# A change to a kernel

A Trainium2 kernel in raw Bass for eight cores. Each change is traced through the code before it is run; then its result is given, and at the end why.

## The inputs

From the reference program:

~~~python
D_MODEL = 1024
BATCH = 1
SEQ = 1024
DEPTH = 1
CHUNK = 64
PLE_DIM = 256
EPS = 1e-6
ATT_HEADS = 16
ATT_KV_HEADS = 4
ATT_HEAD_DIM = 64
WINDOW = 128
WINDOW_CHUNKS = WINDOW // CHUNK
REL_BUCKETS = 32
REL_MAX_DIST = 128
SSM_D_INNER = 2 * D_MODEL
SSM_HEAD_DIM = 64
SSM_HEADS = SSM_D_INNER // SSM_HEAD_DIM
SSM_GROUPS = 4
SSM_STATE = 128
SSM_CONV = 4
SSM_CONV_DIM = SSM_D_INNER + 2 * SSM_GROUPS * SSM_STATE
PEER_HEADS = 8
PEER_N_KEYS = 128
PEER_EXPERTS = PEER_N_KEYS * PEER_N_KEYS
PEER_TOPK = 16
PEER_QUERY_DIM = 256
PEER_HALF = PEER_QUERY_DIM // 2
PEER_TOKEN_BLOCK = 128
ATT_Q_W = ATT_HEADS * ATT_HEAD_DIM
ATT_KV_W = ATT_KV_HEADS * ATT_HEAD_DIM
IN_SPLITS = (ATT_Q_W, ATT_KV_W, ATT_KV_W, SSM_D_INNER, SSM_CONV_DIM, SSM_HEADS, D_MODEL, D_MODEL)
IN_WIDTH = sum(IN_SPLITS)
kernel_name = "hybrid_swa_ssd_peer_block"
~~~

The reference program's inputs, by name, type and shape, before any split over the cores:

~~~text
x: float32 [1, 1024, 1024]
p: float32 [1, 1, 1024, 256]
norm_mix_g: float32 [1, 1024]
w_in: float32 [1, 1024, 8736]
q_norm_g: float32 [1, 64]
k_norm_g: float32 [1, 64]
attn_sinks: float32 [1, 16]
rel_bias: float32 [32, 16]
conv_w: float32 [1, 4, 3072]
conv_b: float32 [1, 3072]
dt_bias: float32 [1, 32]
a_log: float32 [1, 32]
d_skip: float32 [1, 32]
ssm_norm_g: float32 [1, 2048]
w_o_attn: float32 [1, 1024, 1024]
w_o_ssm: float32 [1, 2048, 1024]
w_out: float32 [1, 1024, 1024]
norm_ffn_g: float32 [1, 1024]
w_peer_q: float32 [1, 1024, 2048]
peer_sub_keys: float32 [1, 8, 2, 128, 128]
peer_u: float32 [1, 16384, 1024]
peer_v: float32 [1, 16384, 1024]
norm_ple_g: float32 [1, 1024]
w_ple_gate: float32 [1, 1024, 1024]
w_ple: float32 [1, 256, 1024]
~~~

## The kernel

This version passes the check below. Parts that the changes do not touch are left out, as marked.

~~~python
import concourse.bass as bass
import concourse.mybir as mybir
from concourse.bass_utils import run_bass_kernel_spmd
from contextlib import ExitStack
import numpy as np
F32 = mybir.dt.float32
F32R = mybir.dt.float32r
U32 = mybir.dt.uint32
ACT = mybir.ActivationFunctionType
ALU = mybir.AluOpType
AX = mybir.AxisListType
CORES = 8
P = 128
T = 1024
HALF = 512
D = 1024
KD = D // P
BLOCKS = T // P
OWN = BLOCKS - 1
EPS = 1e-6
GROUPS = 4
SSM_HEADS = 32
# ... lines 23 to 41 left out
        self.engine, self.semaphore, self.count = engine, semaphore, 0
    def __call__(self, *instructions):
        for instruction in instructions:
# ... lines 45 to 52 left out
def flat(ap):
    return ap.rearrange("p a b -> p (a b)")
class Constants:
    def __init__(self, nc, ctx):
        self.identity, self.later, self.upto, self.ones = (
            ctx.enter_context(nc.sbuf_tensor("const_" + what, [P, P], F32))[:] for what in ("identity", "later", "upto", "ones"))
class Stream:
    PLACES = 4
    def __init__(self, nc, ctx):
        with nc.sbuf_tensor("split_input", [P, 2, KD, T], F32R) as split_input:
# ... lines 63 to 70 left out
    def load(self, engine, weights, c):
        engine.dma_start(flat(self.place(c)), weights[c * P:(c + 1) * P, :]).then_inc(self.arrived[c % self.PLACES], 16)
# ... lines 73 to 76 left out
    def tile(self, c, t, k):
        at = t * D + k * P
        return self.place(c)[:, at // HALF, at % HALF:at % HALF + P]
Q_HEADS, KV_HEADS, HEAD_DIM = 16, 4, 64
HEADS_PER_KV = Q_HEADS // KV_HEADS
HEAD_ORDER = (0, 2, 1, 3)
HALO = 64
KEYS_SEEN = HALO + P
# ... lines 85 to 87 left out
X_AT = 2 * GROUPS
# ... lines 89 to 95 left out
SPLIT_BEHIND = {0: 2, 1: 5, 4: X_AT} | {n - 2: n for n in range(X_AT + 1, CONV_TILES)}
def prefix_phase(nc, a, const, stream, banks, halo_h, rstd_col, y_own, bias, rel_row_dram):
    name = "prefix"
    ctx = Phase(nc)
    with ctx:
        def sb(what, shape, dt=F32):
            return ctx.enter_context(nc.sbuf_tensor(f"{name}_{what}", shape, dt))
        def ps(what, shape):
            return ctx.enter_context(nc.psum_tensor(f"{name}_{what}", shape, F32))
        def sem(what):
            return ctx.semaphore(f"{name}_{what}")
        two = range(2)
        DEPTH = 4
        h_hi, h_lo = stream.split_input[:, 0, :, :], stream.split_input[:, 1, :, :]
        staging = sb("staging", [P, DEPTH, T])
        decay = staging[:, 0:2, :].rearrange("p b (h t) -> p b h t", h=HEADS_PER_GROUP)
# ... lines 112 to 123 stand in the diff
        rstd = sb("rstd", [P, T])
        padded = sb("padded", [P, T + TAPS - 1])
        square_sum = padded[:, 0:T]
# ... lines 127 to 134 stand in the diff
        onehot, rel_row = flat(causal_cb[0:REL_BUCKETS, :, :])[:, 0:REL_COUNT], flat(c_own[0:Q_HEADS, :, :])[:, 0:REL_COUNT]
        state = sb("state", [P, 2, HALF])
        from_state = sb("from_state", [P, HALF])
        skip = sb("skip", [P, 2, P])
        valid = sb("valid", [P, BLOCKS])
        dt_bias, rate, d_skip = (sb(what, [P, SSM_HEADS]) for what in ("dt_bias", "rate", "d_skip"))
        dt = sb("dt", [P, BLOCKS, SSM_HEADS])
        work = [sb(f"work{k}", [P, BLOCKS, SSM_HEADS]) for k in range(4)]
        step = sb("step", [P, BLOCKS, SSM_HEADS])
        after = sb("after", [P, OWN, SSM_HEADS])
        weight = sb("weight", [P, BLOCKS, SSM_HEADS])
        grown = sb("grown", [P, SSM_HEADS])
        odd_banks = ps("odd_banks", [P, 2, HALF])
        turn = ps("turn", [P, 2, HALF])
        small = ps("small", [P, HALF])
        sums = ps("sums", [P, 4, P])
        turn_blocks = turn[:, :, :].rearrange("p a (c k) -> p (a c) k", k=P)
        raw_in = [sem(f"raw_in{b}") for b in range(RAW)]
        a_in = [sem(f"a_in{b}") for b in range(DEPTH)]
        (gain_in, small_in, wdt_in, taps_in, high, low, product, evacuated, convolved, silued, turned, b_kept, skipped,
         a_high, a_low, squared, added, summed, inverted, rooted, root_made, root_spread, rstd_ready, chain,
# ... lines 156 to 162 stand in the diff
                "root_made", "root_spread", "rstd_ready", "chain", "wdt_high", "wdt_split", "dt_made", "dt_rows_ready",
# ... lines 164 to 178 stand in the diff
        @block.sync
        def _(sp):
            def load(n):
                sp.dma_start(w_raw[:, n % RAW, :], a["w_xbc"][n * P:(n + 1) * P, :]).then_inc(raw_in[n % RAW], 16)
            load(0)
            for k in range(KD):
                if k >= DEPTH:
                    sp.wait_ge(a_low, k - DEPTH + 1)
                    sp.wait_ge(squared, k - DEPTH + 1)
                    sp.wait_ge(halo_made, k - DEPTH + 1)
# ... lines 189 to 191 left out
                if k == 1:
                    sp.dma_start(flat(wdt_raw[:]), a["w_dt"]).then_inc(wdt_in, 16)
# ... lines 194 to 200 left out
            sp.wait_ge(rest_used, 1)
# ... lines 202 to 204 left out
                stream.load(sp, a["w_stream"], c)
        @block.gpsimd
        def _(pool):
# ... lines 208 to 214 stand in the diff
            for k in range(KD):
                pool.wait_ge(a_in[k % DEPTH], 16 * (k // DEPTH + 1))
                pool.tensor_scalar(halo_h[:, k, :], staging[:, k % DEPTH, T - HALO_COLS:], gain[:, k:k + 1], None,
                                   ALU.mult).then_inc(halo_made, 1)
                if k == 1:
                    pool.dma_start(taps[:], a["conv"]).then_inc(taps_in, 16)
                    for dst, what in ((dt_bias, "dt_bias"), (rate, "a_log"), (d_skip, "d_skip")):
                        pool.dma_start(dst[:], a[what].partition_broadcast(P)).then_inc(small_in, 16)
                    pool.dma_start(valid[:], a["valid"]).then_inc(small_in, 16)
            pool.wait_ge(row_ready, 1)
# ... lines 225 to 234 stand in the diff
            pool.wait_ge(small_in, 64)
            pool.wait_ge(dt_acted, 1)
            link(pool.tensor_scalar(one_more, small_exp, 1.0, None, ALU.add))
# ... lines 238 to 241 left out
            pool.sem_inc(rounded_ready, 1)
# ... lines 243 to 245 left out
            pool.wait_ge(rounded_inverted, 1)
# ... lines 247 to 258 left out
        def _(pe):
# ... lines 260 to 270 left out
            def multiply_last():
# ... lines 272 to 276 left out
                mm.then_inc(rest_used, 1)
# ... lines 278 to 302 left out
            def sum_squares():
                pe.wait_ge(added, KD - 1)
                for c in range(BLOCKS):
                    mm = pe.matmul(turn[:, 0, c:c + 1], square_sum[:, c * P:(c + 1) * P], const.ones[:, 0:1],
                                   start=True, stop=True)
                mm.then_inc(summed, 1)
            def spread_root():
                pe.wait_ge(root_made, 1)
                for half in two:
                    mm = pe.matmul(turn[:, half, :], const.ones,
                                   diagonal[:, 4 * half:4 * half + 4, :].rearrange("p a b -> p (a b)"),
                                   start=True, stop=True)
                mm.then_inc(root_spread, 1)
            def multiply_dt():
                pe.wait_ge(wdt_split, 1)
# ... lines 318 to 327 stand in the diff
                if is_c(n):
                    pe.wait_ge(raw_in[n % RAW], 16 * (n // RAW + 1))
                    pe.wait_ge(halo_made, KD)
# ... lines 331 to 334 left out
                    return
                pe.wait_ge(low, order(n) + 1)
                for k in range(KD):
# ... lines 338 to 348 stand in the diff
                mm.then_inc(turned, 1)
# ... lines 350 to 357 stand in the diff
                earlier = OWN * SSM_HEADS
                pe.matmul(small[:, 0:earlier], const.later, flat(step[:, 0:OWN, :]), start=True, stop=False)
                pe.matmul(small[:, 0:earlier], const.ones, flat(after[:]), start=False, stop=True)
                pe.matmul(small[:, earlier:earlier + SSM_HEADS], const.upto, step[:, OWN, :],
                          start=True, stop=True).then_inc(steps_summed, 1)
            def multiply_cb():
                pe.wait_ge(silued, X_AT)
                for g in range(GROUPS):
                    mm = pe.matmul(sums[:, g, :], b_own[:, g, :], c_own[:, g, :], start=True, stop=True)
# ... lines 367 to 378 left out
            def sum_tile(j):
# ... lines 380 to 385 left out
                for c in range(OWN):
                    pe.matmul(sums[:, slot, :], b_nat[:, c, g, :], x_scaled[:, j % 2, c, :],
                                   start=(c == 0), stop=(c == OWN - 1))
                pe.wait_ge(decay_ready, 2 * g + 2)
                for h in two:
                    mm = pe.matmul(sums[:, 2 + slot, 64 * h:64 * h + 64],
# ... lines 392 to 394 left out
            def read_state(g):
                pe.wait_ge(state_kept, TILES_PER_GROUP * (g + 1))
                pe.wait_ge(segments_read, min(2 * g + 4, 2 * GROUPS))
                pe.matmul(small[:, :], c_own[:, g, :], state[:, g % 2, :], start=True, stop=True).then_inc(off_made, 1)
            def raise_clock():
                pe.wait_ge(ones_made, 1)
                for _ in range(WARM_UP):
                    pe.matmul(turn[:, 0, 0:P], const.ones, const.ones, start=True, stop=True)
# ... lines 403 to 421 stand in the diff
                elif n == CONV_TILES - 1:
                    multiply_last()
                elif n == CONV_TILES:
                    keys_and_values(0)
                elif n == CONV_TILES + 1:
# ... lines 427 to 431 left out
                if X_AT <= n - 1 < CONV_TILES:
                    turn_tile(n - 1)
                if n == X_AT:
                    sum_steps()
                    multiply_cb()
                if X_AT <= n - 2 < CONV_TILES:
# ... lines 438 to 445 left out
        def _(act):
            def split(n):
# ... lines 448 to 450 left out
                act.activation(w_hi[:, order(n) % 2, :], w_raw[:, n % RAW, :], ACT.Copy).then_inc(high, 1)
            def start():
                split(0)
                act.wait_ge(gain_in, 16)
                for k in range(KD):
                    act.wait_ge(a_in[k % DEPTH], 16 * (k // DEPTH + 1))
                    part, g = staging[:, k % DEPTH, :], gain[:, k:k + 1]
                    act.activation(h_hi[:, k, :], part, ACT.Copy, scale=g).then_inc(a_high, 1)
                    if k >= 3:
                        act.wait_ge(added, k - 2)
                    act.activation(square_sum if k == 0 else square[:, k % 2, :], part, ACT.Square).then_inc(squared, 1)
# ... lines 462 to 478 stand in the diff
                    act.activation(c_own[:, TILES[n][1], :], conv[:, n % 3, 0:P], ACT.Silu).then_inc(silued, 1)
                    return
                tile = conv[:, n % 3, :]
                if n >= X_AT:
                    act.activation(tile, tile, ACT.Silu).then_inc(silued, 1)
                    return
                act.activation(tile, tile, ACT.Silu).then_inc(silued, 1)
                act.wait_ge(silued, n + 1)
                act.activation(b_own[:, TILES[n][1], :], tile[:, OWN * P:], ACT.Copy)
            def keep_b(n):
                act.wait_ge(turned, order(n) + 1)
                act.activation(b_nat[:, :, TILES[n][1], :], turn_blocks[:, 0:OWN, :], ACT.Copy).then_inc(b_kept, 1)
# ... lines 491 to 498 left out
            def decays():
                act.wait_ge(steps_summed, 1)
                act.activation(flat(weight[:, 0:OWN, :]), small[:, 0:OWN * SSM_HEADS], ACT.Exp)
                act.activation(grown[:], small[:, OWN * SSM_HEADS:BLOCKS * SSM_HEADS], ACT.Exp).then_inc(decays_out, 1)
            def segment_decays(g, r):
# ... lines 504 to 508 left out
                act.activation(decay[:, g % 2, 4 * r:4 * r + 4, :], small[:, :].rearrange("p (h t) -> p h t", h=4),
                               ACT.Exp).then_inc(segments_read, 1)
            def keep_state(j):
                g, k = divmod(j, TILES_PER_GROUP)
                act.wait_ge(within_made, j + 1)
                if k == 0 and g >= 2:
# ... lines 515 to 521 stand in the diff
                for b in TURN_B.get(n, ()):
                    keep_b(b)
                if n == X_AT:
                    decays()
# ... lines 526 to 531 left out
                g, r = divmod(n - X_AT, TILES_PER_GROUP)
                if 0 <= g < GROUPS and r < 2:
                    segment_decays(g, r)
                if X_AT <= n - 2 < CONV_TILES:
                    keep_state(n - 2 - X_AT)
        @block.vector
        def _(dve):
            link = Links(dve, chain)
            def split(n):
                dve.wait_ge(high, order(n) + 1)
                dve.tensor_tensor(w_lo[:, order(n) % 2, :], w_raw[:, n % RAW, :], w_hi[:, order(n) % 2, :].bitcast(F32),
                                  ALU.subtract).then_inc(low, 1)
            def split_input():
                dve.wait_ge(gain_in, 16)
                for k in range(KD):
                    dve.wait_ge(a_high, k + 1)
                    dve.scalar_tensor_tensor(out=h_lo[:, k, :], in0=staging[:, k % DEPTH, :], scalar=gain[:, k:k + 1],
                                             in1=h_hi[:, k, :].bitcast(F32), op0=ALU.mult, op1=ALU.subtract
                                             ).then_inc(a_low, 1)
                    if k >= 1:
# ... lines 552 to 554 left out
                        dve.tensor_tensor(square_sum, square_sum, square[:, k % 2, :], ALU.add).then_inc(added, 1)
# ... lines 556 to 559 left out
            def norm():
                dve.wait_ge(summed, 1)
                link(dve.tensor_scalar(mean[:], turn[:, 0, 0:BLOCKS], 1.0 / D, EPS, ALU.mult, ALU.add))
                dve.reciprocal(aux[:], mean[:]).then_inc(inverted, 1)
# ... lines 564 to 570 stand in the diff
                dve.wait_ge(product, n + 1)
                cols = C_COLS if is_c(n) else T
                place = padded_c[:] if is_c(n) else padded[:, TAPS - 1:]
                link(dve.tensor_tensor(place, bank(n)[:, 0:cols], rstd[:, T - cols:], ALU.mult))
                dve.sem_inc(evacuated, 1)
            def convolve(n):
# ... lines 577 to 592 left out
                    if k < TAPS - 2:
                        link(ins)
                ins.then_inc(convolved, 1)
# ... lines 596 to 603 stand in the diff
                dve.wait_ge(dt_turned, 1)
                link(dve.tensor_tensor(raw_dt, small[:, 0:BLOCKS * SSM_HEADS].rearrange("p (c h) -> p c h", h=SSM_HEADS),
                                       dt_bias[:].unsqueeze(1).to_broadcast(STEPS), ALU.add))
                link(dve.scalar_tensor_tensor(out=small_exp, in0=raw_dt, scalar=-1.0, in1=raw_dt, op0=ALU.mult, op1=ALU.max))
                dve.sem_inc(dt_asked, 1)
            def invert_rounded():
                dve.wait_ge(rounded_ready, 1)
                dve.reciprocal(step[:], step[:]).then_inc(rounded_inverted, 1)
# ... lines 612 to 615 left out
            def mask_cb():
                dve.wait_ge(cb_made, 1)
                dve.tensor_tensor(causal_cb[:], sums[:, :, :], const.upto.unsqueeze(1).to_broadcast([P, GROUPS, P]),
# ... lines 619 to 627 left out
            def weigh_decay(g):
                for r in two:
                    dve.wait_ge(segments_read, 2 * g + r + 1)
                    part = decay[:, g % 2, 4 * r:4 * r + 4, :]
                    dve.tensor_tensor(part, part, causal_cb[:, g:g + 1, :].to_broadcast([P, 4, P]),
                                      ALU.mult).then_inc(decay_ready, 1)
            def scale_x(j):
                dve.wait_ge(turned, order(X_AT + j) + 1)
# ... lines 636 to 650 left out
            def add_state(g):
                dve.wait_ge(off_made, g + 1)
                heads = slice(HEADS_PER_GROUP * g, HEADS_PER_GROUP * (g + 1))
                shape = [P, HEADS_PER_GROUP, 64]
                link(dve.tensor_tensor(from_state[:].rearrange("p (h d) -> p h d", d=64),
                                       small[:, :].rearrange("p (h d) -> p h d", d=64),
# ... lines 657 to 659 left out
                out = y_own[:, g * HALF:(g + 1) * HALF]
                dve.tensor_tensor(out, out, from_state[:], ALU.add)
            def make_rel_row():
                dve.wait_ge(row_made, 1)
                dve.tensor_copy(rel_row, small[0:Q_HEADS, 0:REL_COUNT]).then_inc(row_ready, 1)
            dve.memset(const.ones, 1.0).then_inc(ones_made, 1)
# ... lines 666 to 672 stand in the diff
            dve.wait_ge(rstd_ready, 1)
            for n in range(CONV_TILES + 3):
                if n < CONV_TILES:
# ... lines 676 to 684 left out
                if n == X_AT - 1:
                    dve.wait_ge(steps_ready, 1)
                    spread_steps(0)
                if n == X_AT:
# ... lines 689 to 702 left out
NORMED = Q_HEADS + 2 * KV_HEADS
Q_TILES = Q_HEADS * HEAD_DIM // P
# ... lines 705 to 715 left out
TOP = 16
# ... lines 717 to 719 left out
class ExpertInputs:
    def __init__(self, nc, ctx, halo_h):
        def sb(what, shape):
            return ctx.enter_context(nc.sbuf_tensor("experts_" + what, shape, F32))
# ... lines 724 to 728 left out
    def load(self, engine, a):
# ... lines 730 to 732 left out
        for dst, source in loads:
            engine.dma_start(dst[:], source).then_inc(self.arrived, 16)
        self.all = 16 * (len(loads) + 1)
    def load_embedding(self, engine, a):
        engine.dma_start(flat(self.w_ple), a["w_ple"]).then_inc(self.arrived, 16)
def mix_phase(nc, a, const, stream, banks, experts, halo_h, rstd_col, y, bias, x1, mixed, x_t):
    name = "mix"
    ctx = Phase(nc)
    with ctx:
        def sb(what, shape, dt=F32):
            return ctx.enter_context(nc.sbuf_tensor(f"{name}_{what}", shape, dt))
        def ps(what, shape):
            return ctx.enter_context(nc.psum_tensor(f"{name}_{what}", shape, F32))
        def sem(what):
            return ctx.semaphore(f"{name}_{what}")
# ... lines 748 to 750 left out
        q_t, k_t = sb("q_t", [P, Q_TILES, P]), sb("k_t", [P, 4, 2 * P])
        qk, square = sb("qk", [P, NORMED, HEAD_DIM]), sb("square", [P, NORMED * HEAD_DIM])
# ... lines 753 to 761 left out
        attended_hi, attended_lo = (sb(what, [P, Q_TILES, P], F32R) for what in ("attended_hi", "attended_lo"))
# ... lines 763 to 776 left out
        o_acc = ps("o_acc", [P, 2, 2, P])
        turn = ps("turn", [P, 4, P])
# ... lines 779 to 802 left out
        def turn_bank(r):
            b = TURN_BANK[r]
            if b == 0:
                return turn[:, :, :]
            if b <= 2:
                return t_acc[:, b - 1, :, :]
            if b == 3:
                return o_acc[:, :, :, :].rearrange("p a b c -> p (a b) c")
            return s_acc[:, 2 * (b - 4):2 * (b - 3), :].rearrange("p a (b c) -> p (a b) c", c=P)
# ... lines 812 to 815 left out
        def _(sp):
            sp.dma_start(sink[:], a["attn_sinks"].partition_broadcast(P)).then_inc(small_in, 16)
            for dst, what in ((qk_gain, "qk_norm_g"), (y_gain, "ssm_norm_g")):
                sp.dma_start(dst[:], a[what]).then_inc(small_in, 16)
# ... lines 820 to 830 left out
        def _(pe):
# ... lines 832 to 845 left out
            def output_split(o, blocks):
# ... lines 847 to 849 left out
                hi, lo = {"q": (own_hi, own_lo), "z": (own_hi, own_lo), "gs": (own_hi, own_lo), "ga": (own_hi, own_lo), "os": (y_hi, y_lo), "oa": (attended_hi, attended_lo), "out": (mixed_hi, mixed_lo)}[kind]
# ... lines 851 to 966 left out
        def _(act):
            own = rstd_col[:, OWN:OWN + 1]
            def take(o):
# ... lines 970 to 973 left out
                if kind == "kv":
                    root = rstd_col[:, OWN - 1 + o:OWN + o]
                    at = Q_HEADS + KV_HEADS * o
                    act.activation(flat(qk[:, at:at + KV_HEADS, :]), source[:, 0:HALF // 2], ACT.Copy, scale=root)
                    act.activation(v[:, o, :], source[:, HALF // 2:], ACT.Copy, scale=root).then_inc(act_taken, 1)
                elif kind == "q":
                    heads = flat(qk[:, 8 * (o - 2):8 * (o - 1), :])
                    act.activation(heads, source, ACT.Copy, scale=own).then_inc(act_taken, 1)
                elif kind == "z":
                    act.activation(z[:, (o - 4) * HALF:(o - 3) * HALF], source, ACT.Silu, scale=own).then_inc(act_taken, 1)
                else:
                    branch_of, half = divmod(o - 8, 2)
                    act.activation(gates[:, branch_of, half * HALF:(half + 1) * HALF], source, ACT.Sigmoid,
                                   scale=own).then_inc(act_taken, 1)
            def norm_qk():
                act.wait_ge(act_taken, 4)
                act.activation(square[:], flat(qk[:]), ACT.Square).then_inc(qk_squared, 1)
                act.wait_ge(qk_inverted, 1)
                act.activation(head_root[:], head_aux[:], ACT.Sqrt).then_inc(qk_rooted, 1)
# ... lines 993 to 999 stand in the diff
                    act.activation(k_t[:, :, at:at + P], turn_bank(r), ACT.Copy,
                                   scale=qk_gain[:, 1:2]).then_inc(turn_kept, 1)
                elif r < QK_ROUNDS + Y_ROUNDS:
                    for n in range(4):
                        j = 4 * (r - QK_ROUNDS) + n
                        ins = act.activation(y_hi[:, j, :], turn_bank(r)[:, n, :], ACT.Copy, scale=y_gain[:, j:j + 1])
                    ins.then_inc(high_kept, 1)
                else:
                    at = 4 * (r - QK_ROUNDS - Y_ROUNDS)
                    act.activation(mixed_hi[:, at:at + 4, :], turn_bank(r), ACT.Copy).then_inc(high_kept, 1)
            def split(c):
# ... lines 1011 to 1014 left out
                elif c == 12:
# ... lines 1016 to 1021 left out
                for half in range(2):
                    act.activation(high_part(c, half), stream.place(c)[:, HALVES[half], :], ACT.Copy).then_inc(high_made, 1)
            def split_own():
                act.activation(own_hi, halo_h[:, :, P:], ACT.Copy).then_inc(own_high, 1)
# ... lines 1026 to 1036 left out
            def keep_probs(s):
# ... lines 1038 to 1040 left out
                act.activation(prob_t[:, :, :, :], t_acc[:, :, :, :], ACT.Copy).then_inc(probs_kept, 1)
            def square_y():
                for g in range(GROUPS):
                    act.wait_ge(gated, g + 1)
                    part = slice(g * HALF, (g + 1) * HALF)
# ... lines 1046 to 1092 left out
        def _(dve):
# ... lines 1094 to 1113 left out
            def tops(s):
# ... lines 1115 to 1118 left out
                dve.scalar_tensor_tensor(out=score[:, b, :, :], in0=s_acc[:, :, 0:KEYS_SEEN], scalar=HEAD_DIM ** -0.5,
                                         in1=bias[:, heads, :], op0=ALU.mult, op1=ALU.add).then_inc(scaled, 1)
# ... lines 1121 to 1124 left out
                dve.tensor_tensor(sink_gap[:, b, :], sink[:, heads], top[:, b, :], ALU.subtract).then_inc(topped, 1)
            def normalise(s):
# ... lines 1127 to 1130 left out
                dve.tensor_tensor(prob[:, b, :, HALO:], prob[:, b, :, HALO:],
                                  inverse[:, b, :].unsqueeze(2).to_broadcast([P, 4, KEYS_SEEN]),
                                  ALU.mult).then_inc(probs_ready, 1)
# ... lines 1134 to 1141 stand in the diff
                if r < QK_ROUNDS + Y_ROUNDS:
                    for n in range(4):
                        j = 4 * (r - QK_ROUNDS) + n
                        ins = dve.scalar_tensor_tensor(out=y_lo[:, j, :], in0=turn_bank(r)[:, n, :], scalar=y_gain[:, j:j + 1],
                                                       in1=y_hi[:, j, :].bitcast(F32), op0=ALU.mult, op1=ALU.subtract)
                else:
                    at = 4 * (r - QK_ROUNDS - Y_ROUNDS)
                    ins = dve.tensor_tensor(mixed_lo[:, at:at + 4, :], turn_bank(r), mixed_hi[:, at:at + 4, :].bitcast(F32),
                                            ALU.subtract)
                ins.then_inc(turn_kept, 1)
            def split(c, halves=(0, 1)):
                for i in halves:
                    half = HALVES[i]
                    dve.wait_ge(high_made, 2 * SPLITS.index(c) + i + 1)
                    dve.tensor_tensor(stream.rest(c)[:, half, :], stream.place(c)[:, half, :],
                                      high_part(c, i).bitcast(F32), ALU.subtract).then_inc(rest_made, 1)
            def split_own():
                dve.wait_ge(own_high, 1)
                dve.tensor_tensor(own_lo, halo_h[:, :, P:], own_hi.bitcast(F32), ALU.subtract).then_inc(own_split, 1)
            def gate_y(g):
                dve.wait_ge(act_taken, 5 + g)
                part = slice(g * HALF, (g + 1) * HALF)
                dve.tensor_tensor(y[:, part], y[:, part], z[:, part], ALU.mult).then_inc(gated, 1)
            def norm_y():
# ... lines 1166 to 1170 left out
                for g in range(GROUPS):
                    part = slice(g * HALF, (g + 1) * HALF)
                    dve.tensor_scalar(y[:, part], y[:, part], y_root[:, g:g + 1], None, ALU.mult).then_inc(y_normed, 1)
            def take(o):
                dve.wait_ge(product, made(o))
                kind, half = OUTPUTS[o][0], o % 2
                part = slice(half * HALF, (half + 1) * HALF)
                if kind == "os":
                    dve.wait_ge(act_taken, 10)
                    dve.tensor_tensor(branch[:, part], banks[:, o % 2, :], gates[:, 0, part], ALU.mult).then_inc(dve_taken, 1)
                elif kind == "oa":
# ... lines 1182 to 1184 left out
                    dve.tensor_tensor(mixed[:, part], mixed[:, part], branch[:, part], ALU.add).then_inc(mixed_ready, 1)
                else:
                    dve.wait_ge(x_own_in, 16)
                    dve.tensor_tensor(x1[:, part], banks[:, o % 2, :], x_own[:, part], ALU.add).then_inc(x1_made, 1)
# ... lines 1189 to 1246 left out
def peer_phase(nc, a, const, stream, gate_acc, experts, x1, x_t, x_parts, x2, out_dram, stored):
    name = "peer"
    ctx = Phase(nc)
    with ctx:
        def sb(what, shape, dt=F32):
            return ctx.enter_context(nc.sbuf_tensor(f"{name}_{what}", shape, dt))
        def ps(what, shape):
            return ctx.enter_context(nc.psum_tensor(f"{name}_{what}", shape, F32))
        def sem(what):
            return ctx.semaphore(f"{name}_{what}")
        two = range(2)
        RING, QUAD, DIAGONALS = 8, 4, 4
# ... lines 1259 to 1261 left out
        rows = sb("rows", [P, RING, 2 * D])
# ... lines 1263 to 1270 left out
        place, part = sb("place", [P, TOP], U32), sb("part", [P, 2, TOP], U32)
# ... lines 1272 to 1283 left out
        turn = ps("turn", [P, KD, P])
# ... lines 1285 to 1395 left out
        def _(act):
# ... lines 1397 to 1403 left out
            for head in range(PEER_HEADS):
# ... lines 1405 to 1407 left out
                act.activation(query[:, head % 2, :, :], query_acc[:, head % 2, :, :], ACT.Copy).then_inc(query_kept, 1)
# ... lines 1409 to 1413 left out
            for n, slots in enumerate(ROUNDS):
                first, end = slots[0], slots[-1] + 1
                if first == 2 * TOP:
                    act.wait_ge(ple_made, 1)
                    act.activation(ple[:], flat(gate_acc[:, :, :]), ACT.Copy).then_inc(ple_kept, 1)
# ... lines 1419 to 1431 left out
                if n in PIECES:
# ... lines 1433 to 1436 left out
                    act.activation(gate_high[half][:, blocks, :], stream.place(GATE_CHUNK + half)[:, blocks, :],
                                   ACT.Copy).then_inc(gate_split, 1)
            for part in two:
                blocks = slice(part * KD // 2, (part + 1) * KD // 2)
                act.wait_ge(turn_kept, part + 1)
                act.activation(x_hi[:, blocks, :], x_t[:, blocks, :], ACT.Copy).then_inc(x_high, 1)
# ... lines 1443 to 1454 left out
        def _(dve):
# ... lines 1456 to 1526 left out
            for n, slots in enumerate(ROUNDS):
# ... lines 1528 to 1533 left out
                if n in PIECES:
# ... lines 1535 to 1537 left out
                    dve.tensor_tensor(stream.rest(GATE_CHUNK + half)[:, blocks, :], stream.place(GATE_CHUNK + half)[:, blocks, :],
                                      gate_high[half][:, blocks, :].bitcast(F32), ALU.subtract).then_inc(gate_rest, 1)
# ... lines 1540 to 1545 left out
            for half in two:
# ... lines 1547 to 1549 left out
                dve.tensor_tensor(x_t[:, blocks, :], turn[:, blocks, :], gains, ALU.mult).then_inc(turn_kept, 1)
            for half in two:
                blocks = slice(half * KD // 2, (half + 1) * KD // 2)
                dve.wait_ge(x_high, half + 1)
                dve.tensor_tensor(x_lo[:, blocks, :], x_t[:, blocks, :], x_hi[:, blocks, :].bitcast(F32), ALU.subtract
# ... lines 1555 to 1561 left out
            for half in two:
                part_cols = slice(half * HALF, (half + 1) * HALF)
                dve.wait_ge(opened, half + 1)
                dve.wait_ge(ple_kept, 1)
                link(dve.tensor_tensor(gated[:, part_cols], gated[:, part_cols], ple[:, part_cols], ALU.mult))
                dve.tensor_tensor(gated[:, part_cols], gated[:, part_cols], x2[:, part_cols], ALU.add).then_inc(finished, 1)
NEGATIVE = -1e30
# ... lines 1569 to 1575 stand in the diff
    rel = np.arange(REL_COUNT) - (REL_COUNT - P)
    near = np.abs(rel)
    far = 8 + sum((rel * rel >= 64 * 2 ** q).astype(np.int64) for q in range(1, 8))
    bucket = np.where(rel > 0, 16, 0) + np.where(near < 8, near, far)
    c["bucket_onehot"] = (np.arange(REL_BUCKETS)[:, None] == bucket[None, :]).astype(np.float32)
    c["count"] = np.broadcast_to(np.arange(TOP, dtype=np.float32), (P, TOP)).copy()
    return c
def core_constants(core):
    at = np.arange(P)
# ... lines 1585 to 1591 stand in the diff
        def sb(what, shape):
            return ctx.enter_context(nc.sbuf_tensor(what, shape, F32))
        const = Constants(nc, ctx)
# ... lines 1595 to 1601 left out
        bias = sb("bias", [P, Q_HEADS, KEYS_SEEN])
        banks = ctx.enter_context(nc.psum_tensor("banks", [P, 2, HALF], F32))
        prefix_phase(nc, a, const, stream, banks, halo_h, rstd_col, y, bias, rel_row)
        experts, x_t = ExpertInputs(nc, ctx, halo_h), sb("x_t", [P, KD, P])
        mix_phase(nc, a, const, stream, banks, experts, halo_h, rstd_col, y, bias, x1, x2, x_t)
# ... lines 1607 to 1620 left out
def shared_arrays(i):
    one = {k: v[0] for k, v in i.items() if k != "rel_bias"}
# ... lines 1623 to 1630 left out
    return {
# ... lines 1632 to 1643 left out
        "qk_norm_g": np.stack([np.tile(one["q_norm_g"], 2), np.tile(one["k_norm_g"], 2)], axis=1),
# ... lines 1645 to 1672 left out
~~~

## The check

Each version is built for the chip and then run in the instruction-level simulator with its race detector on. The run must end, and the outputs must be finite and agree with the reference within bounds. A version can fail by a data race, a semaphore race, a deadlock, NaN or inf, wrong values, a read of memory that it has not written, or a refusal by the build. The simulator fills memory that was never written with NaN and refuses most reads of bytes that still belong to an earlier tile. The race detector takes semaphore waits and drains, with what follows from them, as order. Queue order serves between TensorE's matmuls and transposes, except in the row-tile case below; on another engine it does not order a compute instruction's write after an earlier compute instruction's read, whatever the distance. It also counts as data races, when nothing orders them, two engines on one PSUM bank and 32-partition quadrant, reads included; two matmuls from different row tiles of one tiling mode into one bank and quadrant; and two Pool instructions in which different Q7 cores both read or both write the same 16 partitions, the cores being counted from each operand's start partition. A wait on an engine's compute instruction covers its earlier compute instructions. Most reads of SBUF or PSUM bytes last written under another tensor's name are refused, padding included.

## Change 1, to the kernel above

~~~diff
--- before.py
+++ after.py
@@ -112,12 +112,12 @@
         x_scaled = staging[:, 2:4, :].rearrange("p b (c k) -> p b c k", c=BLOCKS)
         RAW = 3
         w_raw, w_hi, w_lo = sb("w_raw", [P, RAW, D]), sb("w_hi", [P, 2, D], F32R), sb("w_lo", [P, 2, D], F32R)
-        wdt_raw, wdt_hi, wdt_lo = (sb("wdt_" + what, [P, KD, SSM_HEADS], dt)
-                                   for what, dt in (("raw", F32), ("hi", F32R), ("lo", F32R)))
+        wdt_raw, wdt_parts = sb("wdt_raw", [P, KD, SSM_HEADS]), sb("wdt_parts", [P, KD, 2 * SSM_HEADS], F32R)
+        wdt_hi, wdt_lo = wdt_parts[:, :, 0:SSM_HEADS], wdt_parts[:, :, SSM_HEADS:]
         square = sb("square", [P, 2, T])
         steps_in = square[:, 0, :].rearrange("p (h t) -> p h t", h=HEADS_PER_GROUP)
         diagonal = square[:, 0, :].rearrange("p (c t) -> p c t", t=P)
-        dt_rows = square[0:SSM_HEADS, 1, :]
+        dt_rows = square[0:2 * SSM_HEADS, 1, :]
         gain = sb("gain", [P, KD])
         taps = sb("taps", [P, CONV_TILES, TAPS + 1])
         mean, aux = sb("mean", [P, BLOCKS]), sb("aux", [P, BLOCKS])
@@ -127,8 +127,7 @@
         padded_c = sb("padded_c", [P, C_COLS])
         conv = sb("conv", [P, 3, T])
         b_nat = sb("b_nat", [P, OWN, GROUPS, P])
-        bias_rev = b_nat[:].rearrange("p c g n -> p (c g n)")[:, 0:Q_HEADS * KEYS_SEEN].rearrange("p (h k) -> p h k", h=Q_HEADS)
-        mask, flip = sb("mask", [P, KEYS_SEEN]), sb("flip", [P, P])
+        mask = sb("mask", [P, KEYS_SEEN])
         rel_bias = sb("rel_bias", [REL_BUCKETS, Q_HEADS])
         b_own, c_own = sb("b_own", [P, GROUPS, P]), sb("c_own", [P, GROUPS, P])
         causal_cb = sb("causal_cb", [P, GROUPS, P])
@@ -156,7 +155,7 @@
          wdt_high, wdt_split, dt_made, dt_rows_ready, dt_turned, dt_asked, dt_acted, steps_ready, steps_summed, decays_out,
          weight_ready, cb_made, cb_ready, steps_spread, segments_made, segments_read, decay_ready, x_ready,
          state_kept, within_made, y_started, off_made, off_added, rel_small_in, const_in, row_made, row_ready, row_stored, rel_in,
-         flipped, bias_out, halo_made, rest_used, ones_made, pool_chain, rounded_ready, rounded_inverted) = (
+         halo_made, rest_used, ones_made, pool_chain, rounded_ready, rounded_inverted) = (
             sem(s) for s in (
                 "gain_in", "small_in", "wdt_in", "taps_in", "high", "low", "product", "evacuated", "convolved", "silued",
                 "turned", "b_kept", "skipped", "a_high", "a_low", "squared", "added", "summed", "inverted", "rooted",
@@ -164,15 +163,13 @@
                 "dt_turned", "dt_asked", "dt_acted", "steps_ready", "steps_summed", "decays_out", "weight_ready", "cb_made",
                 "cb_ready", "steps_spread", "segments_made", "segments_read", "decay_ready", "x_ready",
                 "state_kept", "within_made", "y_started", "off_made", "off_added", "rel_small_in", "const_in", "row_made", "row_ready",
-                "row_stored", "rel_in", "flipped", "bias_out", "halo_made", "rest_used", "ones_made", "pool_chain", "rounded_ready", "rounded_inverted"))
+                "row_stored", "rel_in", "halo_made", "rest_used", "ones_made", "pool_chain", "rounded_ready", "rounded_inverted"))
         STEPS = [P, BLOCKS, SSM_HEADS]
         raw_dt, small_exp, one_more, log = (w[:] for w in work)
         def is_c(n):
             return TILES[n][0] == "c"
         def order(n):
             return SPLIT.index(n)
-        def flipped_pair(n):
-            return turn[:, n % 2, 0:2 * KEYS_SEEN]
         def bank(n):
             return flat((odd_banks if n % 2 else banks)[:, :, :])
         block = ctx.enter_context(nc.Block())
@@ -208,7 +205,7 @@
             pool.dma_start(gain[:], a["norm_mix_g"]).then_inc(gain_in, 16)
             for dst, what in ((rel_bias[:], "rel_bias"), (onehot, "bucket_onehot")):
                 pool.dma_start(dst, a[what]).then_inc(rel_small_in, 16)
-            for dst, what in ((const.identity, "identity"), (const.later, "later"), (const.upto, "upto"), (flip[:], "flip"),
+            for dst, what in ((const.identity, "identity"), (const.later, "later"), (const.upto, "upto"),
                               (mask[:], "band_mask")):
                 pool.dma_start(dst, a[what]).then_inc(const_in, 16)
             pool.wait_ge(gain_in, 16)
@@ -225,10 +222,9 @@
             pool.dma_start(rel_row_dram, rel_row).then_inc(row_stored, 16)
             pool.wait_ge(row_stored, 16)
             toeplitz = bass.AP(rel_row_dram.tensor, 0, [[1, P], [REL_COUNT, Q_HEADS], [1, KEYS_SEEN]])
-            pool.dma_start(bias_rev, toeplitz).then_inc(rel_in, 16)
+            pool.dma_start(bias[:], toeplitz).then_inc(rel_in, 16)
             pool.wait_ge(rel_in, 16)
-            pool.wait_ge(const_in, 80)
-            pool.wait_ge(bias_out, Q_HEADS // 2)
+            pool.wait_ge(const_in, 64)
             pool.tensor_tensor(bias[:], bias[:], mask[:].unsqueeze(1).to_broadcast([P, Q_HEADS, KEYS_SEEN]), ALU.add)
             link = Links(pool, pool_chain)
             rounded, lost = step[:], dt[:]
@@ -318,10 +314,11 @@
                 for k in range(KD):
                     if k == KD // 4:
                         spread_root()
-                    for n_pass, (w, h) in enumerate(((wdt_hi, h_hi), (wdt_hi, h_lo), (wdt_lo, h_hi))):
-                        for half, out in enumerate((small[0:SSM_HEADS, :], flat(sums[0:SSM_HEADS, :, :]))):
-                            mm = pe.matmul(out, w[:, k, :], h[:, k, half * HALF:(half + 1) * HALF],
-                                           start=(k == 0 and n_pass == 0), stop=(k == KD - 1 and n_pass == 2))
+                    parts = ((2 * SSM_HEADS, h_hi), (SSM_HEADS, h_lo))
+                    for n_pass, (rows, h) in enumerate(parts if k < KD - 1 else parts[::-1]):
+                        for half, out in enumerate((small[0:rows, :], flat(sums[0:rows, :, :]))):
+                            mm = pe.matmul(out, wdt_parts[:, k, 0:rows], h[:, k, half * HALF:(half + 1) * HALF],
+                                           start=(k == 0 and n_pass == 0), stop=(k == KD - 1 and n_pass == 1))
                 mm.then_inc(dt_made, 1)
             def multiply(n):
                 pe.wait_ge(evacuated, n - 1)
@@ -338,11 +335,9 @@
                     multiply_input(n, k)
             def turn_tile(n):
                 pe.wait_ge(silued, n + 1)
-                if n == 0:
-                    pe.wait_ge(bias_out, Q_HEADS // 2)
-                elif n <= X_AT:
+                if 0 < n <= X_AT:
                     pe.wait_ge(b_kept, order(n))
-                else:
+                elif n > X_AT:
                     pe.wait_ge(skipped, n - X_AT)
                 for c in range(BLOCKS):
                     mm = pe.transpose(turn_blocks[:, c, :], conv[:, n % 3, c * P:(c + 1) * P], const.identity)
@@ -350,8 +345,10 @@
             def turn_dt():
                 pe.wait_ge(dt_rows_ready, 1)
                 for c in range(BLOCKS):
-                    mm = pe.transpose(small[:, c * SSM_HEADS:(c + 1) * SSM_HEADS], dt_rows[:, c * P:(c + 1) * P],
-                                      const.identity[0:SSM_HEADS, 0:SSM_HEADS])
+                    for part in two:
+                        rows = slice(part * SSM_HEADS, (part + 1) * SSM_HEADS)
+                        mm = pe.matmul(small[:, c * SSM_HEADS:(c + 1) * SSM_HEADS], dt_rows[rows, c * P:(c + 1) * P],
+                                       const.identity[rows, rows], start=(part == 0), stop=(part == 1))
                 mm.then_inc(dt_turned, 1)
             def sum_steps():
                 pe.wait_ge(steps_ready, 1)
@@ -403,19 +400,9 @@
             def rel_rows():
                 pe.wait_ge(rel_small_in, 32)
                 pe.matmul(small[0:Q_HEADS, 0:REL_COUNT], rel_bias[:], onehot, start=True, stop=True).then_inc(row_made, 1)
-            def flip_bias():
-                pe.wait_ge(rel_in, 16)
-                pe.wait_ge(const_in, 80)
-                pe.wait_ge(rstd_ready, 1)
-                for n in range(Q_HEADS // 2):
-                    if n >= 2:
-                        pe.wait_ge(bias_out, n - 1)
-                    pe.matmul(flipped_pair(n), flip[:], flat(bias_rev[:, 2 * n:2 * n + 2, :]),
-                              start=True, stop=True).then_inc(flipped, 1)
             raise_clock()
             multiply_as_it_comes()
             multiply_dt()
-            flip_bias()
             for n in range(2, CONV_TILES + 3):
                 if n < CONV_TILES - 1:
                     multiply(n)
@@ -462,17 +449,12 @@
                     if k == 1:
                         split(1)
                 act.wait_ge(wdt_in, 16)
-                act.activation(wdt_hi[:], wdt_raw[:], ACT.Copy).then_inc(wdt_high, 1)
+                act.activation(wdt_hi, wdt_raw[:], ACT.Copy).then_inc(wdt_high, 1)
                 act.wait_ge(inverted, 1)
                 act.activation(rstd_col[:], aux[:], ACT.Sqrt).then_inc(rooted, 1)
                 act.wait_ge(root_spread, 1)
                 act.activation(rstd[:], flat(turn[:, :, :]), ACT.Copy).then_inc(rstd_ready, 1)
                 split(2)
-            def keep_bias():
-                for n in range(Q_HEADS // 2):
-                    act.wait_ge(flipped, n + 1)
-                    act.activation(bias[:, 2 * n:2 * n + 2, :], flipped_pair(n).rearrange("p (a b) -> p a b", a=2),
-                                   ACT.Copy).then_inc(bias_out, 1)
             def silu(n):
                 act.wait_ge(convolved, n + 1)
                 if is_c(n):
@@ -515,7 +497,6 @@
                     act.wait_ge(off_made, g - 1)
                 act.activation(state[:, g % 2, k * P:(k + 1) * P], sums[:, j % 2, :], ACT.Copy).then_inc(state_kept, 1)
             start()
-            keep_bias()
             for n in range(CONV_TILES + 2):
                 if n > 0 and n in SPLIT_BEHIND:
                     split(SPLIT_BEHIND[n])
@@ -564,7 +545,7 @@
                 dve.wait_ge(rooted, 1)
                 refine_root(dve, link, mean[:], rstd_col[:], aux[:])
                 shape = [P, BLOCKS, P]
-                dve.wait_ge(const_in, 80)
+                dve.wait_ge(const_in, 64)
                 dve.tensor_tensor(diagonal, const.identity.unsqueeze(1).to_broadcast(shape),
                                   rstd_col[:].unsqueeze(2).to_broadcast(shape), ALU.mult).then_inc(root_made, 1)
             def evacuate(n):
@@ -596,8 +577,9 @@
                 dve.wait_ge(convolved, n + 1)
             def keep_dt_rows():
                 dve.wait_ge(dt_made, 1)
-                dve.tensor_tensor(dt_rows[:, 0:HALF], small[0:SSM_HEADS, :], rstd[0:SSM_HEADS, 0:HALF], ALU.mult)
-                dve.tensor_tensor(dt_rows[:, HALF:], flat(sums[0:SSM_HEADS, :, :]), rstd[0:SSM_HEADS, HALF:],
+                rows = slice(0, 2 * SSM_HEADS)
+                dve.tensor_tensor(dt_rows[:, 0:HALF], small[rows, :], rstd[rows, 0:HALF], ALU.mult)
+                dve.tensor_tensor(dt_rows[:, HALF:], flat(sums[rows, :, :]), rstd[rows, HALF:],
                                   ALU.mult).then_inc(dt_rows_ready, 1)
             def ask_exps():
                 dve.wait_ge(small_in, 64)
@@ -666,7 +648,7 @@
             split(0)
             split_input()
             dve.wait_ge(wdt_high, 1)
-            dve.tensor_tensor(wdt_lo[:], wdt_raw[:], wdt_hi[:].bitcast(F32), ALU.subtract).then_inc(wdt_split, 1)
+            dve.tensor_tensor(wdt_lo, wdt_raw[:], wdt_hi.bitcast(F32), ALU.subtract).then_inc(wdt_split, 1)
             norm()
             dve.memset(padded[:, 0:TAPS - 1], 0.0)
             dve.wait_ge(taps_in, 16)
@@ -993,7 +975,7 @@
             def keep_round(r):
                 act.wait_ge(turned, r + 1)
                 if r < 2:
-                    act.activation(q_t[:, 4 * r:4 * r + 4, :], turn_bank(r), ACT.Copy,
+                    act.activation(q_t[:, 4 * r:4 * r + 4, ::-1], turn_bank(r), ACT.Copy,
                                    scale=qk_gain[:, 0:1]).then_inc(turn_kept, 1)
                 elif r < QK_ROUNDS:
                     at = (r - 2) * P
@@ -1134,8 +1116,9 @@
             def drain(s):
                 dve.wait_ge(summed_up, s + 1)
                 tiles = slice(2 * s, 2 * s + 2)
-                link(dve.tensor_copy(attended_hi[:, tiles, :], o_acc[:, s % 2, :, :]))
-                dve.tensor_tensor(attended_lo[:, tiles, :], o_acc[:, s % 2, :, :], attended_hi[:, tiles, :].bitcast(F32),
+                forward = o_acc[:, s % 2, :, ::-1]
+                link(dve.tensor_copy(attended_hi[:, tiles, :], forward))
+                dve.tensor_tensor(attended_lo[:, tiles, :], forward, attended_hi[:, tiles, :].bitcast(F32),
                                   ALU.subtract).then_inc(drained, 1)
             def keep_rest(r):
                 dve.wait_ge(high_kept, r - QK_ROUNDS + 1)
@@ -1569,7 +1552,6 @@
 def shape_constants():
     c = {}
     c["identity"] = np.eye(P, dtype=np.float32)
-    c["flip"] = np.ascontiguousarray(c["identity"][::-1])
     at = np.arange(P)
     c["later"] = (at[:, None] > at[None, :]).astype(np.float32)
     c["upto"] = (at[:, None] <= at[None, :]).astype(np.float32)
@@ -1585,7 +1567,7 @@
     age = np.arange(KEYS_SEEN)[None, :] // HALO - (at // HALO)[:, None]
     seen = ((age == 0) | (age == 1)) & ((core > 0) | (np.arange(KEYS_SEEN)[None, :] >= HALO))
     valid = np.broadcast_to(np.arange(BLOCKS)[None, :] >= OWN - core, (P, BLOCKS))
-    return {"band_mask": np.where(seen, 0.0, NEGATIVE).astype(np.float32), "valid": valid.astype(np.float32)}
+    return {"band_mask": np.where(seen, 0.0, NEGATIVE).astype(np.float32)[::-1], "valid": valid.astype(np.float32)}
 def build_layer(nc, a, out):
     rel_row = nc.dram_tensor("scratch_rel_row", (Q_HEADS, REL_COUNT), F32, kind="Internal").ap()
     with ExitStack() as ctx:
~~~

### Trace

1. Hunks in order.
- `wdt_hi`/`wdt_lo` become the two 32-column halves of `wdt_parts`, and `dt_rows` grows from 32 to 64 partitions of `square[:, 1, :]`.
- `bias_rev` (a view of `b_nat`) and `flip` go.
- Semaphores `flipped` and `bias_out` and the helper `flipped_pair` go.
- Pool issues four constant DMAs instead of five, sends the toeplitz DMA straight into `bias`, and waits `const_in` 64.
- `multiply_dt` makes two passes per k, of 64 and 32 output rows, into `small` and `sums`.
- `turn_tile(0)` loses its `bias_out` wait.
- `turn_dt` uses two K=32 matmuls per block in place of a transpose.
- `flip_bias` (PE) and `keep_bias` (ACT) go.
- `norm` waits `const_in` 64, and `keep_dt_rows` handles 64 rows.
- `wdt_lo` is written into its half.
- `q_t` is written with reversed tokens, `o_acc` is read reversed, and the `band_mask` rows are reversed.

2. The `const_in` count. The remaining DMAs are identity, later, upto and mask: 4 x 16 = 64. Both printed waits ask for 64, so the full value is reachable and still means that all four have landed.

3. `multiply_dt` at k=0: `(64, h_hi)` goes first with start=True on `small[0:64]` and on `sums[0:64]`, which are separate tensors. Then `(32, h_lo)` accumulates onto rows 0:32. At k=3 both passes run with start=False. At k=7 the order is reversed: `h_lo` on 32 rows, then `h_hi` on 64 rows with stop=True. Rows 0:32 collect hi·hi + hi·lo and rows 32:64 collect lo·hi. These are the old three products, split in two. `start` clears quadrants 0 and 1 once, before any later add. All of these matmuls have K=128, so there are no row tiles. `spread_root` at k=2 writes `turn`, another tensor. The arithmetic holds.

4. Operands of that matmul: `wdt_hi` is written by ACT (`wdt_high`), and `wdt_lo` by DVE with `.then_inc(wdt_split, 1)` after `dve.wait_ge(wdt_high, 1)`. PE does `pe.wait_ge(wdt_split, 1)`. Both halves are written under the name `wdt_parts` before the read.

5. `keep_dt_rows`: `rows = slice(0, 64)`; in0 is `small`, which is PSUM, and in1 is `rstd`, which is SBUF. That makes one PSUM input, starting at partition 0. `rstd` is filled on all 128 partitions by the ones-matmul spread. Legal.

6. `turn_dt`, c=0. Part 0: `rows` = 0:32, stationary `dt_rows[0:32, 0:128]` (K=32, M=128), moving `identity[0:32, 0:32]`, output `small[:, 0:32]`, start=True. Part 1: `rows` = 32:64, stationary `dt_rows[32:64, 0:128]`, moving `identity[32:64, 32:64]`, the same output, stop=True. Numerically this gives (row h + row 32+h) transposed, which is the wanted dt. The question is where the two matmuls sit in the array.

7. Per the Trainium skill's TensorE page, the row position of a tile follows the operands' start partition in SBUF. Part 0 is therefore row tile 0 and part 1 row tile 32. Both have K=32 and M=128, so the tiling mode is one and the same. Both write all 128 partitions of `small`, the same bank and all four quadrants. Between them stands no wait: the loop `for part in two:` issues them back to back, and the only increment is `mm.then_inc(dt_turned, 1)` after c=7.

8. Does TensorE queue order close that? The Trainium skill's PSUM page says that two TensorE writes from different row tiles of one tiling mode into one bank and quadrant collide, with error 1004 from four fp32 columns up; here there are 32 columns. The check states the same exception to queue order. c=3 (columns 96:128) and c=7 (columns 224:256) repeat it, and part 1 of block c also meets part 0 of block c+1. Sixteen matmuls alternate row tiles in one bank. Nothing closes this; it is a data race on every schedule.

9. The removed blocks carried waits. PE waited on `rstd_ready` in `flip_bias` before writing `turn`. Now `turn_tile` writes `turn` after `pe.wait_ge(silued, n + 1)`. That silu is on ACT after the `rstd` copy of `turn`, and a wait covers earlier ACT instructions. Ordered.

10. PE's `const_in` wait also went. `turn_dt` reads identity after `dt_rows_ready`, which DVE raises after `norm`'s `const_in` 64. `turn_tile` reaches the same wait through silued and convolved. Ordered.

11. `keep_bias` tied ACT to `flipped`, which followed `rel_in` and therefore `row_stored`. `rel_row` is `flat(c_own[0:Q_HEADS, :, :])[:, 0:REL_COUNT]`, read by the Pool DMA that increments `row_stored`. ACT later writes `c_own[:, TILES[n][1], :]` for the c tiles. Is the DMA's read still before that write? The c tile's `multiply` waits on `halo_made`, which Pool raises before that DMA is issued. Printed waits on DVE that follow the DMA are `rounded_ready` in `invert_rounded` and `steps_ready` at n = 7. A c tile convolved before the first of them would have no printed edge. The `TILES` order and parts of the loops are left out, so this is a possible second race, not a proven one.

12. Reversal of the queries. Toeplitz row p, unflipped, belongs to query 127-p, since the old flip mapped p to 127-p. `q_t[..., ::-1]` puts query 127-p at column p, so score row p matches the `bias` row. The mask rows are reversed by `[::-1]`, the keys are untouched, and the sinks are per head. `o_acc` has reversed token columns and `forward` undoes that for both hi and lo. The values agree. The reversed steps lie in the free dimension of ACT's SBUF write and DVE's PSUM read, not in dim 0.

13. The direct `bias` DMA: the shape [128, 16, 192] matches, and `pool.wait_ge(rel_in, 16)` precedes the add. `keep_bias` no longer reads `turn` and `b_nat` no longer carries an alias, so `turn_tile(0)` and `keep_b` need no `bias_out`.

14. Weighing. The bias, weight-packing and count parts hold. The certain fault is step 8: row tiles 0 and 32 both writing the bank of `small` with no wait between them. Step 11 is a possible race of the same class, later in the run. No build rule is seen to be broken, and the arithmetic would be right if the race were not counted. The forecast is that the race detector reports a PSUM conflict between the two matmuls of `turn_dt`.

Verdict before the run: it fails with a data race (chance of passing: 5 in 100).

### Result

The version failed with a data race.

~~~text
PsumBankConflict: PSUM bank conflict (core 0): PE WRITE(prefix_small) and the earlier PE WRITE(prefix_small) both use PSUM bank 6, partitions 0-31, and nothing orders them: the earlier instruction is PE instruction #212 and engine PE is only synchronized with PE instructions through #163. PSUM collision: two Tensor Engine matmuls from different row tiles (stationary operands at SBUF partitions 0 and 32, tiling mode 32x128) write the same PSUM bank quadrant (partitions 0-127 and 0-127) without ordering. The PE array runs different row tiles of one tiling mode concurrently; on trn2 this is NRT error 1004 (PSUM_COLLISION) at 4 or more fp32 columns per matmul and silently wrong sums at 1-2 columns.
Prior Instruction I-434 :  PE Matmult out=[dt.float32@prefix_small_set:[[512, 128], [1, 32]]] in=[dt.float32@const_identity_set:[[128, 32], [1, 32]], dt.float32@prefix_square_set+1024:[[2048, 32], [1, 128]]] start_tensor_calc=True stop_tensor_calc=False tile_size=(32, 128) tile_position=(0, 0) 
Current Instruction I-435 :  PE Matmult out=[dt.float32@prefix_small_set:[[512, 128], [1, 32]]] in=[dt.float32@const_identity_set+4128:[[128, 32], [1, 32]], dt.float32@prefix_square_set+66560:[[2048, 32], [1, 128]]] start_tensor_calc=False stop_tensor_calc=True tile_size=(32, 128) tile_position=(32, 0) 
~~~

## Why change 1 failed

Another version passed the same check. Against the failing version (the hunks that bear on the fault; one other is left out):

~~~diff
--- before.py
+++ after.py
@@ -127,7 +127,7 @@
         padded_c = sb("padded_c", [P, C_COLS])
         conv = sb("conv", [P, 3, T])
         b_nat = sb("b_nat", [P, OWN, GROUPS, P])
-        mask = sb("mask", [P, KEYS_SEEN])
+        mask, fold = sb("mask", [P, KEYS_SEEN]), sb("fold", [2 * SSM_HEADS, SSM_HEADS])
         rel_bias = sb("rel_bias", [REL_BUCKETS, Q_HEADS])
         b_own, c_own = sb("b_own", [P, GROUPS, P]), sb("c_own", [P, GROUPS, P])
         causal_cb = sb("causal_cb", [P, GROUPS, P])
@@ -206,7 +206,7 @@
             for dst, what in ((rel_bias[:], "rel_bias"), (onehot, "bucket_onehot")):
                 pool.dma_start(dst, a[what]).then_inc(rel_small_in, 16)
             for dst, what in ((const.identity, "identity"), (const.later, "later"), (const.upto, "upto"),
-                              (mask[:], "band_mask")):
+                              (fold[:], "fold"), (mask[:], "band_mask")):
                 pool.dma_start(dst, a[what]).then_inc(const_in, 16)
             pool.wait_ge(gain_in, 16)
             for k in range(KD):
@@ -345,10 +345,8 @@
             def turn_dt():
                 pe.wait_ge(dt_rows_ready, 1)
                 for c in range(BLOCKS):
-                    for part in two:
-                        rows = slice(part * SSM_HEADS, (part + 1) * SSM_HEADS)
-                        mm = pe.matmul(small[:, c * SSM_HEADS:(c + 1) * SSM_HEADS], dt_rows[rows, c * P:(c + 1) * P],
-                                       const.identity[rows, rows], start=(part == 0), stop=(part == 1))
+                    mm = pe.matmul(small[:, c * SSM_HEADS:(c + 1) * SSM_HEADS], dt_rows[:, c * P:(c + 1) * P], fold[:],
+                                   start=True, stop=True)
                 mm.then_inc(dt_turned, 1)
             def sum_steps():
                 pe.wait_ge(steps_ready, 1)
@@ -458,6 +456,7 @@
             def silu(n):
                 act.wait_ge(convolved, n + 1)
                 if is_c(n):
+                    act.wait_ge(row_stored, 16)
                     act.activation(c_own[:, TILES[n][1], :], conv[:, n % 3, 0:P], ACT.Silu).then_inc(silued, 1)
                     return
                 tile = conv[:, n % 3, :]
@@ -545,7 +544,7 @@
                 dve.wait_ge(rooted, 1)
                 refine_root(dve, link, mean[:], rstd_col[:], aux[:])
                 shape = [P, BLOCKS, P]
-                dve.wait_ge(const_in, 64)
+                dve.wait_ge(const_in, 80)
                 dve.tensor_tensor(diagonal, const.identity.unsqueeze(1).to_broadcast(shape),
                                   rstd_col[:].unsqueeze(2).to_broadcast(shape), ALU.mult).then_inc(root_made, 1)
             def evacuate(n):
@@ -1552,6 +1551,7 @@
 def shape_constants():
     c = {}
     c["identity"] = np.eye(P, dtype=np.float32)
+    c["fold"] = np.tile(np.eye(SSM_HEADS, dtype=np.float32), (2, 1))
     at = np.arange(P)
     c["later"] = (at[:, None] > at[None, :]).astype(np.float32)
     c["upto"] = (at[:, None] <= at[None, :]).astype(np.float32)
~~~

`turn_dt` folds the two halves of `dt_rows` with two matmuls per block. With `rows` = 0:32 and then 32:64, both `dt_rows[rows, ...]` and `const.identity[rows, rows]` start at partition 0, then at 32. The operands' start partition picks the row tile, so the pair runs at tile positions (0, 0) and (32, 0) of one mode, 32x128.

Both matmuls write `small[:, c * SSM_HEADS:(c + 1) * SSM_HEADS]`: 32 fp32 columns, all 128 partitions, one bank. No wait stands between them. I-434 (start) and I-435 (stop) are the first such pair, and PE is synchronized with PE only through #163 while the earlier write is #212.

The deciding rule is in the PSUM skill page and in the message: TensorE queue order does not cover two row tiles of one tiling mode in one bank and quadrant. The kernel before the change used one 32-row transpose per block, always at row tile 0.

The repair issues one K=64 matmul per block, `dt_rows[:, ...]` against `fold[:]`, two stacked 32x32 identities. The array adds the halves itself, and every block starts at partition 0, so this is a cure. `fold` makes the 16-count constant DMAs five (it is the fourth in the list), and DVE's `const_in` wait of 80 reaches PE through `dt_rows_ready`.

A chip would be harmed too: the page measured error 1004 from 4 columns up, and here there are 32.

The trace in hindsight. Steps 6 to 8 decided it: start partitions 0 and 32, one mode, one bank, no wait, 8 x 2 = 16 matmuls. The message confirms the tile positions and the mode 32x128.

Step 11 rested on left-out lines. Its doubt about `c_own` is not settled by the message, which stops at the bank conflict. In the failing version no printed edge puts the `row_stored` DMA's read of `rel_row` before ACT's write of `c_own`; the removed `flipped` wait had done so. The passing version leaves no such doubt, since `silu` gains `act.wait_ge(row_stored, 16)` before the write of `c_own`. That the second race comes "later in the run" (step 14) was a guess, not run. The printed hunks of the version that passed leave the bias reversal and weight packing unchanged.

To carry over. When one transpose or matmul is split into accumulating matmuls over partition slices of its operands, compare the start partitions: different row tiles of one tiling mode writing one PSUM bank and quadrant need an order that the TensorE queue does not give. When a block of waits is removed, check which aliased buffers (here `rel_row` in `c_own`) those waits also protected.
